# A change to a kernel

A Trainium2 kernel in Tile. Each change is traced through the code before it is run; then its result is given, and at the end why.

## The inputs

From the reference program:

~~~python
D_MODEL = 2048
BATCH = 1
SEQ = 512
DEPTH = 1
CHUNK = 64
N_META = 16
HEAD_DIM = 128
D_ATTN = D_MODEL // 2
ATTN_HEADS = D_ATTN // HEAD_DIM
POOL_WINDOWS = (2, 4, 8, 16)
N_POOL_GROUPS = len(POOL_WINDOWS)
D_POOL = D_MODEL // 2
POOL_GROUP_DIM = D_POOL // N_POOL_GROUPS
D_FF = 11 * D_MODEL // 4
CONV_WIDTH = 3
Q_BLOCK = 128
EPS = 1e-6
SPLIT_SIZES = (D_ATTN, D_ATTN, D_ATTN, ATTN_HEADS, D_POOL, D_MODEL, D_MODEL)
SPLIT_IDX = tuple(int(i) for i in np.cumsum(SPLIT_SIZES)[:-1])
D_IN = sum(SPLIT_SIZES)
F_OFF = 3 * D_ATTN
kernel_name = 'hybrid_fox_pool_convffn'
_drawn_inputs = setup_inputs
def setup_inputs(seed: int = 0) -> dict:
    key = jax.random.key(seed)
    ks = jax.random.split(key, 18)
    f32 = jnp.float32
    nrm = lambda k, shape, s: jax.random.normal(k, shape, f32) * s
    gain = lambda k, n: jnp.ones((DEPTH, n), f32) + nrm(k, (DEPTH, n), 0.02)
    b_in = nrm(ks[4], (DEPTH, D_IN), 0.02)
    f_bias = jax.random.uniform(ks[5], (DEPTH, ATTN_HEADS), f32, 1.0, 5.0)
    b_in = b_in.at[:, F_OFF:F_OFF + ATTN_HEADS].add(f_bias)
    return {
        'x': nrm(ks[0], (BATCH, SEQ, D_MODEL), 1.0),
        'meta_tokens': nrm(ks[1], (N_META, D_MODEL), 1.0),
        'mix_pre_g': gain(ks[2], D_MODEL),
        'w_in': nrm(ks[3], (DEPTH, D_MODEL, D_IN), D_MODEL ** -0.5),
        'b_in': b_in,
        'w_attn_o': nrm(ks[6], (DEPTH, D_ATTN, D_MODEL), D_ATTN ** -0.5),
        'pool_w': nrm(ks[7], (DEPTH, N_POOL_GROUPS, POOL_GROUP_DIM, POOL_GROUP_DIM), POOL_GROUP_DIM ** -0.5),
        'pool_scale': jnp.ones((DEPTH, D_POOL), f32) + nrm(ks[8], (DEPTH, D_POOL), 0.1),
        'w_pool_o': nrm(ks[9], (DEPTH, D_POOL, D_MODEL), D_POOL ** -0.5),
        'w_out': nrm(ks[10], (DEPTH, D_MODEL, D_MODEL), D_MODEL ** -0.5),
        'mix_post_g': gain(ks[11], D_MODEL),
        'ffn_pre_g': gain(ks[12], D_MODEL),
        'w_ffn_up': nrm(ks[13], (DEPTH, D_MODEL, 2 * D_FF), D_MODEL ** -0.5),
        'ffn_conv_w': nrm(ks[14], (DEPTH, CONV_WIDTH, 2 * D_FF), CONV_WIDTH ** -0.5),
        'ffn_conv_b': nrm(ks[15], (DEPTH, 2 * D_FF), 0.02),
        'w_ffn_down': nrm(ks[16], (DEPTH, D_FF, D_MODEL), D_FF ** -0.5),
        'ffn_post_g': gain(ks[17], D_MODEL),
    }
def setup_inputs(seed=0):
    import zlib
    import numpy as np
    out = dict(_drawn_inputs(seed))
    spreads = {}
    factors = {'mix_pre_g': 2.981,
     'mix_post_g': 3.519,
     'ffn_pre_g': 3.493,
     'ffn_conv_b': 3.475,
     'ffn_post_g': 4.884}
    for name, (base, spread) in spreads.items():
        noise = np.random.default_rng([zlib.crc32(name.encode()), seed]).standard_normal(out[name].shape)
        drawn = base * np.exp(spread * noise) if base else spread * noise
        out[name] = __import__('jax').numpy.asarray(drawn.astype(out[name].dtype))
    for name, factor in factors.items():
        out[name] = (out[name] * factor).astype(out[name].dtype)
    return out
~~~

## The kernel

This version passes the check below. Parts that the changes do not touch are left out, as marked.

~~~python
from contextlib import ExitStack
import concourse.bass as bass
import concourse.tile as tile
from concourse import mybir
from concourse._compat import with_exitstack
F32 = mybir.dt.float32
F32R = mybir.dt.float32r
AF = mybir.ActivationFunctionType
OP = mybir.AluOpType
AX = mybir.AxisListType
PSUM = bass.MemoryType.PSUM
DRAM = bass.MemoryType.DRAM
RAW, HI, LO = 6, 4, 4
NOUT = 6
P = 128
D = 2048
KT = D // P
META = 16
SEQ = 512
L = META + SEQ
T0 = META - 2
NT = L - T0
NA = 258
NB = 256
HB = T0 + NA
H = 8
DFF = 5632
FT = DFF // P
GRP = 4
NG = FT // GRP
EPS = 1e-6
NEG = -1e30
SCALE = P ** -0.5
C_BIN = 0
C_G = [64, 80, 96, 112]
C_W = 128
C_B = C_W + 3 * 88
C_PS = C_B + 88
C_BF = C_PS + 8
C_N = C_BF + 1
def f32(ap):
    return ap.bitcast(F32)
@with_exitstack
def block(ctx, tc, xT, win, wf, wao, wpw, wpo, wout, wup, wdn, consts, out):
    nc = tc.nc
    ctx.enter_context(tc.manual_schedule())
    act, dve, pool, pe = nc.scalar, nc.vector, nc.gpsimd, nc.tensor
    cp = ctx.enter_context(tc.tile_pool(name="const", bufs=1))
    fp = ctx.enter_context(tc.tile_pool(name="act", bufs=68))
    wp = ctx.enter_context(tc.tile_pool(name="wts", bufs=2))
    sp = ctx.enter_context(tc.tile_pool(name="small", bufs=4))
    pp = ctx.enter_context(tc.tile_pool(name="psum", bufs=2, space=PSUM))
    dp = ctx.enter_context(tc.tile_pool(name="dram", bufs=1, space=DRAM))
    def F(name, dt=F32, n=L):
        return fp.tile([P, n], dt, name=name, tag="F")
    def mm_ps(name):
        return pp.tile([P, 1024], F32, name=name, tag="mm", bufs=3)
    def s_ps(name):
        return pp.tile([P, 512], F32, name=name, tag="s", bufs=2)
    cs = cp.tile([P, C_N], F32, name="cs")
    def col(i, n=1):
        return cs[:, i:i + n]
    order = []
    for h in range(H):
        order += [("in", h), ("in", 8 + h), ("in", 16 + h)]
    LAG = 4
# ... lines 67 to 73 left out
    for i in range(16 + LAG2):
        if i < 16:
            order.append(("in", 48 + i))
        if i == 0:
            order.append(("pw",))
        if i >= LAG2 and (i - LAG2) % 2 == 0:
            order.append(("po", (i - LAG2) // 2))
    out_steps = [(i, (0,)) for i in (0, 1)] + [(i, (0, 1)) for i in range(2, NOUT)]
    out_steps += [(i, (0,)) for i in range(NOUT, KT)] + [(i, (1,)) for i in (0, 1, *range(NOUT, KT))]
    order += [("out", i) for i, _ in out_steps]
    NH = 5
    ups = lambda f0, f1: [("up", s * FT + f) for f in range(f0, f1) for s in (0, 1)]
    order += ups(0, NH) * 2
    for g in range(NG):
        if g + 1 < NG:
            order += ups(max(NH, (g + 1) * GRP), (g + 2) * GRP)
        order += [("dn", g, m) for m in range(4)]
    srcs = {
        "in": lambda m: win[m], "ao": lambda c: wao[c], "pw": lambda: wpw, "po": lambda c: wpo[c],
        "out": lambda m: wout[m], "up": lambda m: wup[m], "dn": lambda g, m: wdn[g, m],
    }
    raws, ready = [], []
    at = {"load": 0, "conv": 0, "use": 0}
    NL = 2 * len(order)
    def load_next():
        n = at["load"]
        if n < NL:
            key = order[n // 2]
            raw = wp.tile([P, 1024], F32, name="wraw", tag="wraw", bufs=RAW)
            c = 1024 * (n % 2)
            nc.sync.dma_start(raw, srcs[key[0]](*key[1:])[:, c:c + 1024])
            raws.append(raw)
            at["load"] += 1
    def convert_next(copy=act.copy):
        n = at["conv"]
        if n < NL - 8:
            if n == at["load"]:
                load_next()
            raw = raws[n]
            raws[n] = None
            hi = wp.tile([P, 1024], F32R, name="whi", tag="whi", bufs=HI)
            lo = wp.tile([P, 1024], F32R, name="wlo", tag="wlo", bufs=LO)
            copy(hi, raw)
            dve.tensor_tensor(lo, raw, f32(hi), op=OP.subtract)
            ready.append((hi, lo))
            at["conv"] += 1
    def weights(*key, ahead=1):
        n = at["use"]
        assert order[n] == key, (order[n], key)
        at["use"] += 1
        while at["conv"] < min(NL - 8, 2 * n + 2 + (2 if ahead else -1)):
            convert_next()
        while at["load"] < min(NL, 2 * n + 2 + 2 * ahead + RAW):
            load_next()
        def w(t):
            if t >= 8 and ahead:
                while at["conv"] < min(NL - 8, 2 * n + 5):
                    convert_next()
            c = P * (t % 8)
            hi, lo = ready[2 * n + t // 8]
            return hi[:, c:c + P], lo[:, c:c + P]
        return w
    def last_weights(i):
        at["quarter"] = at.get("quarter", 2 * NL - 2 * 4 * 2)
        while at["quarter"] < min(2 * NL, 2 * NL - 16 + i + 5):
            q = at["quarter"]
            raw = raws[q // 2][:, 512 * (q % 2):512 * (q % 2 + 1)]
            hi, lo = F("dh", F32R, 512), F("dl", F32R, 512)
            split(raw, hi, lo)
            last_w.append((hi, lo))
            at["quarter"] += 1
            while at["load"] < min(NL, q // 2 + 1 + RAW):
                load_next()
        return last_w[i]
    last_w = []
    class Side:
        def __init__(self):
            self.gens, self.wait = [], 0.0
        def add(self, gen):
            self.gens.append(gen)
        def tick(self, us):
            if self.gens:
                self.wait -= us
            while self.gens and self.wait <= 0:
                try:
                    self.wait += next(self.gens[0])
                except StopIteration:
                    self.gens.pop(0)
        def finish(self):
            while self.gens:
                self.wait = 0.0
                self.tick(0.0)
    side = Side()
    def split(src, hi, lo):
        act.copy(hi, src)
        dve.tensor_tensor(lo, src, f32(hi), op=OP.subtract)
    def mm3(parts, nk, w, x):
        us = sum(3 * (xs.stop - xs.start) / 2330.0 for _, xs in parts)
        for k in range(nk):
            wh, wl = w(k)
            xh, xl = x(k)
            for j, (a, b) in enumerate(((wh, xh), (wh, xl), (wl, xh))):
                for po, xs in parts:
                    pe.matmul(po, a, b[:, xs], start=k == 0 and j == 0, stop=k == nk - 1 and j == 2)
            side.tick(us)
    ones = cp.tile([P, P], F32, name="ones")
    pool.memset(ones, 1.0)
    ident = cp.tile([P, P], F32, name="ident")
    pool.affine_select(ident, ones, [[1, P]], OP.is_equal, 0.0, base=0, channel_multiplier=-1)
    def rstd_from(accs, dst, n, ps=None):
        if ps is None:
            ps, c0 = s_ps("ps_rs"), 0
            parts = [(slice(0, n), slice(0, n))]
        else:
            c0, parts = 248, FULL
        for po, c in parts:
            for j, t in enumerate(accs):
                pe.matmul(ps[:, po], ones, t[:, c], start=j == 0, stop=j == len(accs) - 1)
        a, s = F("rs_a", n=n), F("rs_s", n=n)
        dve.tensor_scalar(a, ps[:, c0:c0 + n], 1.0 / D, EPS, op0=OP.mult, op1=OP.add)
        act.activation(s, a, AF.Sqrt)
        dve.reciprocal(dst, s)
        dve.tensor_tensor(s, a, dst, op=OP.mult)
        dve.scalar_tensor_tensor(s, s, -0.5, dst, op0=OP.mult, op1=OP.mult)
        dve.scalar_tensor_tensor(dst, s, 1.5, dst, op0=OP.add, op1=OP.mult)
    FULL = [(slice(248, 512), slice(0, 264)), (slice(512, 776), slice(264, 528))]
    TAIL = [(slice(254, 512), slice(T0, HB)), (slice(512, 768), slice(HB, L))]
    wfr = cp.tile([P, KT * H + KT], F32, name="wfr")
# ... lines 202 to 209 left out
    warm = sp.tile([P, 1], F32, name="warm", bufs=1)
    dve.memset(warm, 0.0)
    act.activation(warm, warm, AF.Identity)
    wf_s2 = [wp.tile([P, 8, P], F32R, name="wf_s", tag="wlo", bufs=LO) for _ in range(2)]
# ... lines 214 to 216 left out
    def split_f(t):
        src = wfr3[:, 8 * t:8 * t + 8]
        act.copy(wf_s2[t][:, :, 0:H], src)
        dve.tensor_tensor(wf_s2[t][:, :, 32:32 + H], src, f32(wf_s2[t][:, :, 0:H]), op=OP.subtract)
# ... lines 221 to 223 left out
    sq = {}
    def square_sum(k):
        if k >= 2:
            (pool if k % 2 else dve).tensor_tensor(xacc[k % 2], xacc[k % 2], sq.pop(k), op=OP.add)
# ... lines 228 to 262 left out
    rstd = cp.tile([P, L], F32, name="rstd")
    c_dram = dp.tile([H, L], F32, name="c_dram")
    ccol = cp.tile([P, 4, H], F32, name="ccol")
    ccol2 = cp.tile([2, H], F32, name="ccol2")
    cmeta = cp.tile([2, H, META], F32, name="cmeta")
    def norm_x():
        dve.tensor_tensor(xacc[0], xacc[0], xacc[1], op=OP.add)
        yield 8.0
        rstd_from(xacc[:1], rstd, L, mm_ps("ps_rs"))
# ... lines 272 to 278 left out
        act.activation(fx, fx, AF.Identity, bias=cs[:H, C_BF:C_BF + 1])
        act.activation(fa, fx, AF.Abs)
        yield 2.0
        act.activation(fa, fa, AF.Exp, scale=-1.0)
# ... lines 283 to 308 left out
    def proj(name, w, full):
        ps = mm_ps(name)
        parts = FULL if full else TAIL
        mm3([(ps[:, po], xs) for po, xs in parts], KT, w, lambda k: (xh[k], xl[k]))
        return ps[:, 248:776] if full else ps[:, 254:768]
    vmeta = cp.tile([P, H, META], F32, name="vmeta")
    ah, al = [None] * H, [None] * H
    s2 = cp.tile([2, H, META], F32, name="s2")
    def qkv(h):
        r = {}
        def evac(nm, base, full, ps):
            cols = slice(0, L) if full else slice(T0, L)
            b = col(C_BIN + base + h)
# ... lines 322 to 333 left out
        for nm, base, full in (("q", 0, False), ("k", 8, True), ("v", 16, True)):
# ... lines 335 to 345 left out
    def crow_load(h):
        crow = F("crow")
        nc.gpsimd.dma_start(crow, c_dram[h:h + 1, :].to_broadcast([P, L]))
        return crow
    def normalise(s, st, nk):
        dve.reciprocal(st[:, 3:4], st[:, 2:3])
        dve.tensor_scalar(s[:, :nk], s[:, :nk], st[:, 3:4], None, op0=OP.mult)
    def attention(h, r):
# ... lines 354 to 359 left out
        vmh = sp.tile([META, P], F32R, name="vmh", bufs=2)
        vml = sp.tile([META, P], F32R, name="vml", bufs=2)
# ... lines 362 to 375 left out
        for i in (3, 2, 1, 0):
# ... lines 377 to 382 left out
                ps = s_ps("ps")
# ... lines 384 to 394 left out
            st = sp.tile([P, 4], F32, name="st", bufs=6)
# ... lines 396 to 419 left out
        mh, ml = F("pth", F32R, SEQ), F("ptl", F32R, SEQ)
# ... lines 421 to 433 left out
    def meta_queries():
        d2 = cp.tile([2, H, META], F32, name="d2")
        dve.tensor_tensor(d2, ccol2.unsqueeze(2).to_broadcast([2, H, META]), cmeta, op=OP.subtract)
        dve.scalar_tensor_tensor(s2, s2, SCALE, d2, op0=OP.mult, op1=OP.add)
        pool.affine_select(s2, s2, [[0, H], [-1, META]], OP.is_ge, NEG, base=T0, channel_multiplier=1)
        m2 = cp.tile([2, H], F32, name="m2")
        z2 = cp.tile([2, H], F32, name="z2")
        dve.reduce_max(m2, s2, axis=AX.X)
        dve.tensor_tensor(s2, s2, m2.unsqueeze(2).to_broadcast([2, H, META]), op=OP.subtract)
        act.activation(s2, s2, AF.Exp)
        dve.reduce_sum(z2, s2, axis=AX.X)
        dve.reciprocal(z2, z2)
        dve.tensor_tensor(s2, s2, z2.unsqueeze(2).to_broadcast([2, H, META]), op=OP.mult)
        mask = cp.tile([P, H, 2], F32, name="mask")
        m1 = cp.tile([P, H, 2], F32, name="m1")
        on = ones[:, :16].rearrange("p (h q) -> p h q", q=2)
# ... lines 450 to 454 left out
        bd = cp.tile([P, H, 2], F32, name="bd")
        dve.tensor_tensor(bd, pt[:, :2].unsqueeze(1).to_broadcast([P, H, 2]), mask, op=OP.mult)
        vm = cp.tile([P, P], F32, name="vm")
# ... lines 458 to 466 left out
    def last_attention(h, r):
        yield from attention(h, r)
        yield from meta_queries()
# ... lines 470 to 473 left out
    def gate(name, m):
        return gate_act(proj(name, weights("in", m), False), m)
    def gate_act(ps, m):
        t = F("gt")
        dve.tensor_tensor(t[:, T0:], ps, rstd[:, T0:], op=OP.mult)
        act.activation(t[:, T0:], t[:, T0:], AF.Sigmoid, bias=col(C_BIN + m))
        return t
    def half_proj(name, w, i, xs_h, xs_l):
        ps = mm_ps(name)
        mm3([(ps[:, po], xs) for po, xs in TAIL], 8, lambda k: w(8 * (i % 2) + k), lambda k: (xs_h[k], xs_l[k]))
        return ps[:, 254:768]
    mp, sig = [], {}
    for i in range(16 + LAG):
        if i < 16:
            sig[i] = gate("pga", 32 + i)
        if i >= LAG:
            j = i - LAG
            if j == 0:
                side.finish()
            if j % 2 == 0:
                w = weights("ao", j // 2)
            ps = half_proj("pao", w, j, ah, al)
            m = sig.pop(j)
            dve.tensor_tensor(m[:, T0:], m[:, T0:], ps, op=OP.mult)
            mp.append(m)
    yh, yl = [], []
    dh, dl = {}, {}
    def pool_out(g, w):
        for a in range(2):
            ps = mm_ps("py")
            mm3([(ps[:, po], xs) for po, xs in TAIL], 2, lambda k: w(4 * g + 2 * a + k),
                lambda k: (dh[2 * g + k], dl[2 * g + k]))
            s = col(C_PS + 2 * g + a)
            hi, lo = F("yh", F32R), F("yl", F32R)
            act.activation(hi[:, T0:], ps[:, 254:768], AF.Identity, scale=s)
            dve.scalar_tensor_tensor(lo[:, T0:], ps[:, 254:768], s, f32(hi[:, T0:]), op0=OP.mult, op1=OP.subtract)
            yh.append(hi)
            yl.append(lo)
    for j in range(8):
        ps = proj("pu", weights("in", 24 + j), True)
        u, d = F("u"), F("d")
        win_ = 2 << (j // 2)
        dve.tensor_tensor(u, ps, rstd, op=OP.mult)
        act.activation(u, u, AF.Identity, bias=col(C_BIN + 24 + j))
        a, sh, v = u, 1, 0
        while sh < win_:
# ... lines 520 to 526 left out
            a, sh = b, sh * 2
        dve.scalar_tensor_tensor(d[:, T0:], a[:, T0:], 1.0 / win_, u[:, T0:], op0=OP.mult, op1=OP.subtract)
        if win_ == 16:
            dve.scalar_tensor_tensor(d[:, T0:T0 + 1], a[:, T0:T0 + 1], 1.0 / (T0 + 1), u[:, T0:T0 + 1],
                                     op0=OP.mult, op1=OP.subtract)
        dh[j], dl[j] = F("dh", F32R), F("dl", F32R)
        split(d[:, T0:], dh[j][:, T0:], dl[j][:, T0:])
    HALF = [(0, NA, T0), (NA, NB, HB)]
    mh, ml = [None] * KT, [None] * KT
    def split_m(e, ks):
        o, n, c = HALF[e]
        for k in ks:
            if e == 0:
                mh[k], ml[k] = F("mh", F32R), F("ml", F32R)
            split(mp[k][:, c:c + n], mh[k][:, c:c + n], ml[k][:, c:c + n])
    for i in range(16 + LAG2):
        if i < 16:
            ps = proj("pgp", weights("in", 48 + i), False)
            if i == 0:
                w = weights("pw")
                for g in range(4):
                    pool_out(g, w)
            sig[i] = gate_act(ps, 48 + i)
        if i >= LAG2:
            j = i - LAG2
            if j % 2 == 0:
                w = weights("po", j // 2)
            ps = half_proj("ppo", w, j, yh, yl)
            t = sig.pop(j)
            dve.tensor_tensor(t[:, T0:], t[:, T0:], ps, op=OP.mult)
            dve.tensor_tensor(mp[j][:, T0:], mp[j][:, T0:], t[:, T0:], op=OP.add)
        if i >= 16:
            split_m(0, range(14) if i == 16 else (14, 15))
    def split_m_later():
        for k in range(KT):
            yield 1.0
            split_m(1, [k])
    side.add(split_m_later())
    r_dram = dp.tile([KT, P, SEQ], F32, name="r_dram")
    hb = [[], []]
    rs2 = rstd[:, T0:]
    mix = [[None] * KT for _ in range(2)]
    macc = [None, None]
    def mixer_out(i, es):
        w = weights("out", i)
        if len(es) == 2:
            big = mm_ps("pw2")
            pss = [big[:, 254:512], big[:, 512:768]]
        else:
            pss = [s_ps("pw")[:, :HALF[es[0]][1]]]
        mm3([(ps, slice(HALF[e][2], HALF[e][2] + HALF[e][1])) for e, ps in zip(es, pss)], KT, w,
            lambda k: (mh[k], ml[k]))
        for e, ps in zip(es, pss):
            n = HALF[e][1]
            t = mix[e][i] = F("mix", n=NA)
            act.copy(t[:, :n], ps)
            sq = F("sq2", n=NA)
            act.activation(sq[:, :n], ps, AF.Square)
            if macc[e] is None:
                macc[e] = sq
            else:
                dve.tensor_tensor(macc[e][:, :n], macc[e][:, :n], sq[:, :n], op=OP.add)
    def mixer_norm(e, mix, acc, pace):
        o, n, c = HALF[e]
        yield 4.0
        rs1, acc2 = F("rs1", n=NA), F("acc3", n=NA)
        xs = [None] * (KT + 3)
        def x_load(i):
            if i < KT:
                xs[i] = F("x2", n=NA)
                nc.sync.dma_start(xs[i][:, :n], xT[i][:, c:c + n])
        for i in range(3):
            x_load(i)
        rstd_from([acc], rs1[:, :n], n)
        rows = []
        for i in range(KT + 2):
            yield pace
            if i < KT:
                t = mix[i]
                dve.scalar_tensor_tensor(t[:, :n], t[:, :n], col(C_G[1] + i), rs1[:, :n], op0=OP.mult, op1=OP.mult)
            if i >= 2:
                p, hl, g, sq = rows[i - 2]
                dve.scalar_tensor_tensor(hl[:, NA:NA + n], p[:, :n], g, f32(hl[:, :n]), op0=OP.mult, op1=OP.subtract)
                if i > 2:
                    pool.tensor_tensor(acc2[:, :n], acc2[:, :n], sq[:, :n], op=OP.add)
                rows[i - 2] = None
            if i < KT:
                pool.tensor_tensor(t[:, :n], t[:, :n], xs[i][:, :n], op=OP.add)
                xs[i] = None
                x_load(i + 3)
                rows.append((t, F("h2", F32R, 516), col(C_G[2] + i), F("sq3", n=NA) if i else acc2))
                s = max(c, META)
                nc.sync.dma_start(r_dram[i][:, s - META:c + n - META], t[:, s - c:n])
            if 1 <= i <= KT:
                p, hl, g, sq = rows[i - 1]
                act.activation(hl[:, :n], p[:, :n], AF.Identity, scale=g)
                act.activation(sq[:, :n], p[:, :n], AF.Square)
                hb[e].append(hl)
        yield 3.0
        rstd_from([acc2], rs2[:, o:o + n], n)
    for n, (i, es) in enumerate(out_steps):
        mixer_out(i, es)
        if n == KT - 1:
            side.finish()
            side.add(mixer_norm(0, mix[0], macc[0], 2.7))
    side.finish()
    side.add(mixer_norm(1, mix[1], macc[1], 2.1))
    yacc = [None] * KT
    def combine(zg, zv, f, acts):
        v, g = F("cv", n=SEQ), F("cv", n=SEQ)
        ms = ((zg, g, f), (zv, v, FT + f))
        for z, a, m in ms:
            act.activation(a, z[:, 2:NT], AF.Identity, scale=col(C_W + 2 * 88 + m), bias=col(C_B + m))
        yield 1.5
        for z, a, m in ms:
            dve.scalar_tensor_tensor(a, z[:, 1:NT - 1], col(C_W + 88 + m), a, op0=OP.mult, op1=OP.add)
        for z, a, m in ms:
            dve.scalar_tensor_tensor(a, z[:, 0:SEQ], col(C_W + m), a, op0=OP.mult, op1=OP.add)
        act.activation(g, g, AF.Gelu_apprx_tanh)
        yield 2.0
        dve.tensor_tensor(g, g, v, op=OP.mult)
        yield 0.7
        hi, lo = F("fh", F32R, SEQ), F("fl", F32R, SEQ)
        split(g, hi, lo)
        acts.append((hi, lo))
        yield 0.1
    def up_half(e, m, z):
        o, n, c = HALF[e]
        w = weights("up", m)
        ps = s_ps("pu0")
        mm3([(ps[:, :n], slice(0, n))], KT, w,
            lambda k: (hb[e][k][:, :n], hb[e][k][:, NA:NA + n]))
        dve.tensor_tensor(z[:, o:o + n], ps[:, :n], rs2[:, o:o + n], op=OP.mult)
    def up_full(m):
        w = weights("up", m)
        ps = mm_ps("pup")
        for k in range(KT):
            wh, wl = w(k)
            for j in range(3):
                a = (wh, wh, wl)[j]
                b = (0, NA, 0)[j]
                for e, (o, n, c) in enumerate(HALF):
                    pe.matmul(ps[:, 254 + o:254 + o + n], a, hb[e][k][:, b:b + n],
                              start=k == 0 and j == 0, stop=k == KT - 1 and j == 2)
            side.tick(3 * NT / 2330.0)
        z = F("z")
        dve.tensor_tensor(z[:, :NT], ps[:, 254:768], rs2, op=OP.mult)
        return z
    acts = [[] for _ in range(NG)]
    def up_group(g):
        for f in range(max(NH, g * GRP), (g + 1) * GRP):
            zg, zv = up_full(f), up_full(FT + f)
            side.add(combine(zg, zv, f, acts[g]))
    zs = {}
    for e in range(2):
        if e == 1:
            side.finish()
        for f in range(NH):
            for m in (f, FT + f):
                if e == 0:
                    zs[m] = F("z")
                up_half(e, m, zs[m])
            if e == 1:
                side.add(combine(zs.pop(f), zs.pop(FT + f), f, acts[f // GRP]))
    def down(g, m4, xs, c0, n, sink):
        w = weights("dn", g, m4)
        for a in range(4):
            ps = s_ps("pd") if a % 2 else mm_ps("pdm")
            mm3([(ps[:, :n], slice(c0, c0 + n))], GRP, lambda k: w(4 * a + k), lambda k: xs[k])
            sink(4 * m4 + a, ps[:, :n])
    def accumulate(i, ps):
        if yacc[i] is None:
            yacc[i] = F("yacc", n=SEQ)
            act.copy(yacc[i], ps)
        else:
            dve.tensor_tensor(yacc[i], yacc[i], ps, op=OP.add)
    for g in range(NG - 1):
        up_group(g + 1)
        assert len(acts[g]) == GRP
        for m4 in range(4):
            down(g, m4, acts[g], 0, SEQ, accumulate)
        acts[g] = None
    side.finish()
    def final(c0, accs, rr):
        yield 4.0
        rs3 = F("rs3", n=256)
        rstd_from(accs, rs3, 256)
        ys = [yacc[i][:, c0:c0 + 256] for i in range(KT)]
        def scale(eng, i):
            if c0:
                eng.tensor_tensor(ys[i], ys[i], rs3, op=OP.mult)
            else:
                dve.scalar_tensor_tensor(ys[i], ys[i], col(C_G[3] + i), rs3, op0=OP.mult, op1=OP.mult)
        def add_out(eng, i):
            eng.tensor_tensor(ys[i], ys[i], rr[i // 2][:, 256 * (i % 2):256 * (i % 2) + 256], op=OP.add)
            nc.sync.dma_start(out[i][:, c0:c0 + 256], ys[i])
        for i in range(0, KT - 1, 3):
            for f in (scale, add_out):
                for j, eng in enumerate((dve, dve, pool) if c0 else (dve, pool, pool)):
                    f(eng, i + j)
            yield 2.2
        for f in (scale, add_out):
            f(dve, KT - 1)
    act.activation(warm, warm, AF.Sqrt)
    wl_ = [None] * KT
    for e in range(2):
        c0 = 256 * e
        acc = F("acc4", n=256)
        accs, todo = [acc], []
        def square(i, y):
            sq = F("sq4", n=256) if i else acc
            act.activation(sq, y, AF.Square)
            if e:
                act.activation(y, y, AF.Identity, scale=col(C_G[3] + i))
            if i >= KT - 3:
                accs.append(sq)
            elif i:
                (dve if i % 2 else pool).tensor_tensor(acc, acc, sq, op=OP.add)
        for i in range(KT):
# ... lines 746 to 749 left out
            mm3([(ps[:, :256], slice(c0, c0 + 256))], GRP,
                lambda k: (wh[:, P * k:P * (k + 1)], wl[:, P * k:P * (k + 1)]), lambda k: acts[NG - 1][k])
            y = yacc[i][:, c0:c0 + 256]
            dve.tensor_tensor(y, y, ps[:, :256], op=OP.add)
            todo.append((i, y))
            if i >= 2:
                square(*todo.pop(0))
        for t in todo:
            square(*t)
        rr = []
        for i in range(0, KT, 2):
            rr.append(F("rr", n=SEQ))
            nc.sync.dma_start(rr[-1].rearrange("p (a n) -> p a n", a=2),
                              r_dram[i:i + 2, :, c0:c0 + 256].rearrange("a p n -> p a n"))
        side.add(final(c0, accs, rr))
    side.finish()
_ORDER = ["xT", "win", "wf", "wao", "wpw", "wpo", "wout", "wup", "wdn", "consts"]
def _arrange(inputs):
    import numpy as np
    a = {k: np.asarray(v) for k, v in inputs.items()}
    r = np.concatenate([a["meta_tokens"], a["x"][0]], axis=0)
    w_in, b_in = a["w_in"][0], a["b_in"][0]
    cols = np.r_[0:3072, 3080:8200]
    def stationary(w):
        k, m = w.shape
        return w.reshape(k // P, P, m // P, P).transpose(2, 1, 0, 3)
    def pairs(w):
        s = stationary(w)
        return s.reshape(s.shape[0] // 2, 2, P, s.shape[2], P).transpose(0, 2, 1, 3, 4)
    def vec(v):
        return v.reshape(-1, P).T
    wd = a["w_ffn_down"][0].reshape(NG, GRP, P, 4, 4, P).transpose(0, 3, 2, 4, 1, 5)
    bf = np.zeros((P, 1), b_in.dtype)
    bf[:H, 0] = b_in[3072:3080]
    consts = np.concatenate(
        [vec(b_in[cols])] + [vec(a[n]) for n in ("mix_pre_g", "mix_post_g", "ffn_pre_g", "ffn_post_g")]
        + [vec(a["ffn_conv_w"][0][j]) for j in range(3)] + [vec(a["ffn_conv_b"][0]), vec(a["pool_scale"][0]), bf],
        axis=1)
    pw = np.stack([stationary(a["pool_w"][0][g]).transpose(1, 0, 2, 3) for g in range(4)])
    res = {
        "xT": r.T.reshape(KT, P, L),
        "win": stationary(w_in[:, cols]).reshape(64, P, 2048),
        "wf": np.concatenate([w_in[:, 3072:3080].reshape(KT, P, H).transpose(1, 0, 2).reshape(P, KT * H),
                              vec(a["mix_pre_g"][0])], axis=1),
        "wao": pairs(a["w_attn_o"][0]).reshape(8, P, 2048),
        "wpw": pw.transpose(1, 0, 2, 3, 4).reshape(P, 2048),
        "wpo": pairs(a["w_pool_o"][0]).reshape(8, P, 2048),
        "wout": stationary(a["w_out"][0]).reshape(KT, P, 2048),
        "wup": stationary(a["w_ffn_up"][0]).reshape(2 * FT, P, 2048),
        "wdn": wd.reshape(NG, 4, P, 2048),
        "consts": consts,
    }
    return {k: np.ascontiguousarray(v) for k, v in res.items()}
def kernel(**inputs):
# ... lines 804 to 808 left out
    args = [nc.dram_tensor(n, arrays[n].shape, F32, kind="ExternalInput").ap() for n in _ORDER]
    out = nc.dram_tensor("out", (KT, P, SEQ), F32, kind="ExternalOutput").ap()
# ... lines 811 to 816 left out
~~~

## The check

Each version is built for the chip and then run in the instruction-level simulator with its race detector on. The run must end, and the outputs must be finite and agree with the reference within bounds. A version can fail by a data race, a semaphore race, a deadlock, NaN or inf, wrong values, a read of memory that it has not written, or a refusal by the build. The simulator fills memory that was never written with NaN and refuses most reads of bytes that still belong to an earlier tile. Tile gives a tile its slot at its first write; tiles of one tag take their slots in the order in which the code first writes them, while other ready work may be reordered; a deadlock over slots is found when the kernel is built.

## Change 1, to the kernel above

~~~diff
--- before.py
+++ after.py
@@ -10,7 +10,8 @@
 AX = mybir.AxisListType
 PSUM = bass.MemoryType.PSUM
 DRAM = bass.MemoryType.DRAM
-RAW, HI, LO = 6, 4, 4
+RAW, HI, LO = 8, 4, 4
+LOOK = 3
 NOUT = 6
 P = 128
 D = 2048
@@ -23,12 +24,14 @@
 NA = 258
 NB = 256
 HB = T0 + NA
+H2 = L - NA
 H = 8
 DFF = 5632
 FT = DFF // P
 GRP = 4
 NG = FT // GRP
 EPS = 1e-6
+NF = 62
 NEG = -1e30
 SCALE = P ** -0.5
 C_BIN = 0
@@ -46,7 +49,7 @@
     ctx.enter_context(tc.manual_schedule())
     act, dve, pool, pe = nc.scalar, nc.vector, nc.gpsimd, nc.tensor
     cp = ctx.enter_context(tc.tile_pool(name="const", bufs=1))
-    fp = ctx.enter_context(tc.tile_pool(name="act", bufs=68))
+    fp = ctx.enter_context(tc.tile_pool(name="act", bufs=NF))
     wp = ctx.enter_context(tc.tile_pool(name="wts", bufs=2))
     sp = ctx.enter_context(tc.tile_pool(name="small", bufs=4))
     pp = ctx.enter_context(tc.tile_pool(name="psum", bufs=2, space=PSUM))
@@ -81,69 +84,140 @@
     out_steps = [(i, (0,)) for i in (0, 1)] + [(i, (0, 1)) for i in range(2, NOUT)]
     out_steps += [(i, (0,)) for i in range(NOUT, KT)] + [(i, (1,)) for i in (0, 1, *range(NOUT, KT))]
     order += [("out", i) for i, _ in out_steps]
-    NH = 5
+    NH = 6
     ups = lambda f0, f1: [("up", s * FT + f) for f in range(f0, f1) for s in (0, 1)]
     order += ups(0, NH) * 2
-    for g in range(NG):
-        if g + 1 < NG:
-            order += ups(max(NH, (g + 1) * GRP), (g + 2) * GRP)
-        order += [("dn", g, m) for m in range(4)]
+    order += [("pair", f) for f in range(NH, FT)]
+    order += [("dn", g, m) for g in range(NG) for m in range(4)]
     srcs = {
         "in": lambda m: win[m], "ao": lambda c: wao[c], "pw": lambda: wpw, "po": lambda c: wpo[c],
         "out": lambda m: wout[m], "up": lambda m: wup[m], "dn": lambda g, m: wdn[g, m],
     }
-    raws, ready = [], []
-    at = {"load": 0, "conv": 0, "use": 0}
-    NL = 2 * len(order)
+    loads, units, base = [], [], []
+    for key in order:
+        base.append(len(units))
+        if key[0] == "pair":
+            at0 = len(loads)
+            for m in (key[1], FT + key[1]):
+                loads += [(wup[m], 0), (wup[m], 1024)]
+            units += [(i, at0) for i in ("11", "12", "S2", "S1", "S3", "S4", "22")]
+        else:
+            for c in (0, 1024):
+                units.append(("", len(loads)))
+                loads.append((srcs[key[0]](*key[1:]), c))
+    raws, ready, sums = {}, {}, {}
+    at = {"load": 0, "conv": 0, "use": 0, "live": 0}
+    NU = len(units)
+    NL = len(loads)
     def load_next():
         n = at["load"]
         if n < NL:
-            key = order[n // 2]
+            src, c = loads[n]
             raw = wp.tile([P, 1024], F32, name="wraw", tag="wraw", bufs=RAW)
-            c = 1024 * (n % 2)
-            nc.sync.dma_start(raw, srcs[key[0]](*key[1:])[:, c:c + 1024])
-            raws.append(raw)
+            nc.sync.dma_start(raw, src[:, c:c + 1024])
+            raws[n] = raw
             at["load"] += 1
+            at["live"] += 1
+    def raw_of(n):
+        while at["load"] <= n:
+            load_next()
+        return raws.get(n)
+    def drop(n):
+        del raws[n]
+        at["live"] -= 1
+    def load_ahead():
+        n = at["conv"]
+        spare = 0 if sums or not any(kind for kind, _ in units[n:n + 12]) else 2
+        while at["load"] < NL and at["live"] < RAW - spare:
+            load_next()
+    def unit_source(kind, n):
+        if kind == "":
+            return raw_of(n), lambda: drop(n)
+        a11, a12, a21, a22 = (raw_of(n + i) for i in range(4))
+        if kind == "11":
+            return a11, lambda: None
+        if kind == "12":
+            return a12, lambda: None
+        if kind == "22":
+            return a22, lambda: drop(n + 3)
+        if kind == "S2":
+            s1, s2 = (wp.tile([P, 1024], F32, name="wsum", tag="wraw", bufs=RAW) for _ in range(2))
+            at["live"] += 2
+            sums.update(s1=s1, s2=s2)
+            dve.tensor_tensor(s1, a21, a22, op=OP.add)
+            dve.tensor_tensor(s2, s1, a11, op=OP.subtract)
+            return s2, lambda: None
+        if kind == "S1":
+            def done():
+                at["live"] -= 1
+            return sums["s1"], done
+        if kind == "S3":
+            dve.tensor_tensor(a21, a11, a21, op=OP.subtract)
+            def done():
+                drop(n)
+                drop(n + 2)
+            return a21, done
+        s2 = sums["s2"]
+        dve.tensor_tensor(s2, a12, s2, op=OP.subtract)
+        def done():
+            drop(n + 1)
+            at["live"] -= 1
+            sums.clear()
+        return s2, done
     def convert_next(copy=act.copy):
         n = at["conv"]
-        if n < NL - 8:
-            if n == at["load"]:
-                load_next()
-            raw = raws[n]
-            raws[n] = None
+        if n < NU - 8:
+            kind, first = units[n]
+            raw, done = unit_source(kind, first)
             hi = wp.tile([P, 1024], F32R, name="whi", tag="whi", bufs=HI)
             lo = wp.tile([P, 1024], F32R, name="wlo", tag="wlo", bufs=LO)
             copy(hi, raw)
             dve.tensor_tensor(lo, raw, f32(hi), op=OP.subtract)
-            ready.append((hi, lo))
+            ready[n] = (hi, lo)
+            done()
             at["conv"] += 1
+    def prepare(n):
+        while at["conv"] < min(NU - 8, n):
+            convert_next()
     def weights(*key, ahead=1):
         n = at["use"]
         assert order[n] == key, (order[n], key)
         at["use"] += 1
-        while at["conv"] < min(NL - 8, 2 * n + 2 + (2 if ahead else -1)):
-            convert_next()
-        while at["load"] < min(NL, 2 * n + 2 + 2 * ahead + RAW):
-            load_next()
+        u = base[n]
+        prepare(u + 2 + (2 if ahead else -1))
+        if ahead:
+            load_ahead()
         def w(t):
             if t >= 8 and ahead:
-                while at["conv"] < min(NL - 8, 2 * n + 5):
-                    convert_next()
+                prepare(u + 5)
+                load_ahead()
             c = P * (t % 8)
-            hi, lo = ready[2 * n + t // 8]
+            hi, lo = ready[u + t // 8]
             return hi[:, c:c + P], lo[:, c:c + P]
         return w
+    def pair_weights(f):
+        n = at["use"]
+        assert order[n] == ("pair", f), (order[n], f)
+        at["use"] += 1
+        u = base[n]
+        def unit(i):
+            prepare(u + i + 1 + LOOK)
+            load_ahead()
+            hi, lo = ready[u + i]
+            return lambda k: (hi[:, P * k:P * (k + 1)], lo[:, P * k:P * (k + 1)])
+        return unit
     def last_weights(i):
-        at["quarter"] = at.get("quarter", 2 * NL - 2 * 4 * 2)
+        at["quarter"] = at.get("quarter", 2 * NL - 16)
         while at["quarter"] < min(2 * NL, 2 * NL - 16 + i + 5):
             q = at["quarter"]
-            raw = raws[q // 2][:, 512 * (q % 2):512 * (q % 2 + 1)]
+            raw = raw_of(q // 2)[:, 512 * (q % 2):512 * (q % 2 + 1)]
             hi, lo = F("dh", F32R, 512), F("dl", F32R, 512)
             split(raw, hi, lo)
             last_w.append((hi, lo))
             at["quarter"] += 1
-            while at["load"] < min(NL, q // 2 + 1 + RAW):
-                load_next()
+            if q % 2:
+                drop(q // 2)
+            load_ahead()
         return last_w[i]
     last_w = []
     class Side:
@@ -167,14 +241,15 @@
     def split(src, hi, lo):
         act.copy(hi, src)
         dve.tensor_tensor(lo, src, f32(hi), op=OP.subtract)
-    def mm3(parts, nk, w, x):
+    def mm3(parts, nk, w, x, more=False):
         us = sum(3 * (xs.stop - xs.start) / 2330.0 for _, xs in parts)
         for k in range(nk):
             wh, wl = w(k)
             xh, xl = x(k)
             for j, (a, b) in enumerate(((wh, xh), (wh, xl), (wl, xh))):
                 for po, xs in parts:
-                    pe.matmul(po, a, b[:, xs], start=k == 0 and j == 0, stop=k == nk - 1 and j == 2)
+                    pe.matmul(po, a, b[:, xs], start=k == 0 and j == 0 and not more,
+                              stop=k == nk - 1 and j == 2)
             side.tick(us)
     ones = cp.tile([P, P], F32, name="ones")
     pool.memset(ones, 1.0)
@@ -531,14 +606,15 @@
                                      op0=OP.mult, op1=OP.subtract)
         dh[j], dl[j] = F("dh", F32R), F("dl", F32R)
         split(d[:, T0:], dh[j][:, T0:], dl[j][:, T0:])
-    HALF = [(0, NA, T0), (NA, NB, HB)]
+    HALF = [(0, NA, T0), (H2 - T0, NA, H2)]
     mh, ml = [None] * KT, [None] * KT
     def split_m(e, ks):
         o, n, c = HALF[e]
         for k in ks:
             if e == 0:
                 mh[k], ml[k] = F("mh", F32R), F("ml", F32R)
-            split(mp[k][:, c:c + n], mh[k][:, c:c + n], ml[k][:, c:c + n])
+            s = slice(c + 2 * e, c + n)
+            split(mp[k][:, s], mh[k][:, s], ml[k][:, s])
     for i in range(16 + LAG2):
         if i < 16:
             ps = proj("pgp", weights("in", 48 + i), False)
@@ -563,76 +639,115 @@
             split_m(1, [k])
     side.add(split_m_later())
     r_dram = dp.tile([KT, P, SEQ], F32, name="r_dram")
+    h_dram = dp.tile([2, KT, P, NA], F32, name="h_dram")
+    act_dram = dp.tile([FT, P, SEQ], F32, name="act_dram")
     hb = [[], []]
-    rs2 = rstd[:, T0:]
     mix = [[None] * KT for _ in range(2)]
     macc = [None, None]
     def mixer_out(i, es):
         w = weights("out", i)
         if len(es) == 2:
             big = mm_ps("pw2")
-            pss = [big[:, 254:512], big[:, 512:768]]
+            pss = [big[:, :NA], big[:, 512:512 + NA]]
         else:
-            pss = [s_ps("pw")[:, :HALF[es[0]][1]]]
-        mm3([(ps, slice(HALF[e][2], HALF[e][2] + HALF[e][1])) for e, ps in zip(es, pss)], KT, w,
+            pss = [s_ps("pw")[:, :NA]]
+        mm3([(ps, slice(HALF[e][2], HALF[e][2] + NA)) for e, ps in zip(es, pss)], KT, w,
             lambda k: (mh[k], ml[k]))
         for e, ps in zip(es, pss):
-            n = HALF[e][1]
-            t = mix[e][i] = F("mix", n=NA)
-            act.copy(t[:, :n], ps)
+            if mix[e][i] is None:
+                both = F("mix", n=2 * NA)
+                mix[e][i & ~1], mix[e][i | 1] = both[:, :NA], both[:, NA:]
+            act.copy(mix[e][i], ps)
             sq = F("sq2", n=NA)
-            act.activation(sq[:, :n], ps, AF.Square)
+            act.activation(sq, ps, AF.Square)
             if macc[e] is None:
                 macc[e] = sq
             else:
-                dve.tensor_tensor(macc[e][:, :n], macc[e][:, :n], sq[:, :n], op=OP.add)
-    def mixer_norm(e, mix, acc, pace):
+                dve.tensor_tensor(macc[e], macc[e], sq, op=OP.add)
+    def mixer_norm(e, mix, acc, pace, pace2):
         o, n, c = HALF[e]
         yield 4.0
-        rs1, acc2 = F("rs1", n=NA), F("acc3", n=NA)
+        rs1, rs2, acc2 = F("rs1", n=NA), F("rs2", n=NA), F("acc3", n=NA)
         xs = [None] * (KT + 3)
         def x_load(i):
             if i < KT:
                 xs[i] = F("x2", n=NA)
-                nc.sync.dma_start(xs[i][:, :n], xT[i][:, c:c + n])
+                nc.sync.dma_start(xs[i], xT[i][:, c:c + n])
         for i in range(3):
             x_load(i)
-        rstd_from([acc], rs1[:, :n], n)
-        rows = []
+        rstd_from([acc], rs1, n)
+        sqs = [None] * KT
+        skip = 2 * e or META - T0
         for i in range(KT + 2):
             yield pace
             if i < KT:
                 t = mix[i]
-                dve.scalar_tensor_tensor(t[:, :n], t[:, :n], col(C_G[1] + i), rs1[:, :n], op0=OP.mult, op1=OP.mult)
-            if i >= 2:
-                p, hl, g, sq = rows[i - 2]
-                dve.scalar_tensor_tensor(hl[:, NA:NA + n], p[:, :n], g, f32(hl[:, :n]), op0=OP.mult, op1=OP.subtract)
-                if i > 2:
-                    pool.tensor_tensor(acc2[:, :n], acc2[:, :n], sq[:, :n], op=OP.add)
-                rows[i - 2] = None
+                dve.scalar_tensor_tensor(t, t, col(C_G[1] + i), rs1, op0=OP.mult, op1=OP.mult)
+            if i > 2:
+                (dve if i % 2 else pool).tensor_tensor(acc2, acc2, sqs[i - 2], op=OP.add)
             if i < KT:
-                pool.tensor_tensor(t[:, :n], t[:, :n], xs[i][:, :n], op=OP.add)
+                pool.tensor_tensor(t, t, xs[i], op=OP.add)
                 xs[i] = None
                 x_load(i + 3)
-                rows.append((t, F("h2", F32R, 516), col(C_G[2] + i), F("sq3", n=NA) if i else acc2))
-                s = max(c, META)
-                nc.sync.dma_start(r_dram[i][:, s - META:c + n - META], t[:, s - c:n])
+                nc.sync.dma_start(r_dram[i][:, c + skip - META:c + n - META], t[:, skip:])
             if 1 <= i <= KT:
-                p, hl, g, sq = rows[i - 1]
-                act.activation(hl[:, :n], p[:, :n], AF.Identity, scale=g)
-                act.activation(sq[:, :n], p[:, :n], AF.Square)
+                sqs[i - 1] = F("sq3", n=NA) if i > 1 else acc2
+                act.activation(sqs[i - 1], mix[i - 1], AF.Square)
+        yield 2.0
+        rstd_from([acc2], rs2, n)
+        for i in range(KT + 1):
+            yield pace2
+            if i:
+                hl = hb[e][i - 1]
+                dve.tensor_tensor(hl[:, NA:], mix[i - 1], f32(hl[:, :NA]), op=OP.subtract)
+            if i < KT:
+                t = mix[i]
+                dve.scalar_tensor_tensor(t, t, col(C_G[2] + i), rs2, op0=OP.mult, op1=OP.mult)
+                hl = F("h2", F32R, 2 * NA)
+                act.copy(hl[:, :NA], t)
+                nc.sync.dma_start(h_dram[e, i], t)
                 hb[e].append(hl)
-        yield 3.0
-        rstd_from([acc2], rs2[:, o:o + n], n)
     for n, (i, es) in enumerate(out_steps):
         mixer_out(i, es)
         if n == KT - 1:
             side.finish()
-            side.add(mixer_norm(0, mix[0], macc[0], 2.7))
+            side.add(mixer_norm(0, mix[0], macc[0], 2.2, 2.0))
     side.finish()
-    side.add(mixer_norm(1, mix[1], macc[1], 2.1))
+    side.add(mixer_norm(1, mix[1], macc[1], 1.8, 1.5))
+    HK = KT // 2
+    ts = {}
+    def sums_of_h():
+        for k in range(HK):
+            t13, t24 = F("t13", n=2 * NA), F("t24", n=2 * NA)
+            for t, parts in ((t13, ((0, k), (1, k))), (t24, ((1, HK + k), (0, HK + k)))):
+                for j, (e, i) in enumerate(parts):
+                    nc.sync.dma_start(t[:, NA * j:NA * (j + 1)], h_dram[e, i])
+            yield 4.0
+            b11, b12, b22, b21 = t13[:, :NA], t13[:, NA:], t24[:, :NA], t24[:, NA:]
+            dve.tensor_tensor(b11, b12, b11, op=OP.subtract)
+            dve.tensor_tensor(b12, b22, b12, op=OP.subtract)
+            h13, l13 = F("h13", F32R, 2 * NA), F("l13", F32R, 2 * NA)
+            act.copy(h13, t13)
+            dve.tensor_tensor(b22, b22, b11, op=OP.subtract)
+            dve.tensor_tensor(b21, b21, b22, op=OP.subtract)
+            h24, l24 = F("h24", F32R, 2 * NA), F("l24", F32R, 2 * NA)
+            act.copy(h24, t24)
+            yield 1.5
+            dve.tensor_tensor(l13, t13, f32(h13), op=OP.subtract)
+            dve.tensor_tensor(l24, t24, f32(h24), op=OP.subtract)
+            for name, h, l, j in (("T1", h13, l13, 0), ("T3", h13, l13, 1), ("T2", h24, l24, 0), ("T4", h24, l24, 1)):
+                ts[name, k] = h[:, NA * j:NA * (j + 1)], l[:, NA * j:NA * (j + 1)]
+            yield 1.5
+    def h_block(e, k):
+        hl = hb[e][k]
+        return hl[:, :NA], hl[:, NA:]
+    BLOCKS = {
+        "11": lambda k: h_block(0, k), "21": lambda k: h_block(0, HK + k), "22": lambda k: h_block(1, HK + k),
+        "T1": lambda k: ts["T1", k], "T2": lambda k: ts["T2", k],
+        "T3": lambda k: ts["T3", k], "T4": lambda k: ts["T4", k],
+    }
     yacc = [None] * KT
-    def combine(zg, zv, f, acts):
+    def combine(zg, zv, f):
         v, g = F("cv", n=SEQ), F("cv", n=SEQ)
         ms = ((zg, g, f), (zv, v, FT + f))
         for z, a, m in ms:
@@ -643,51 +758,72 @@
         for z, a, m in ms:
             dve.scalar_tensor_tensor(a, z[:, 0:SEQ], col(C_W + m), a, op0=OP.mult, op1=OP.add)
         act.activation(g, g, AF.Gelu_apprx_tanh)
-        yield 2.0
+        yield 2.5
         dve.tensor_tensor(g, g, v, op=OP.mult)
-        yield 0.7
-        hi, lo = F("fh", F32R, SEQ), F("fl", F32R, SEQ)
-        split(g, hi, lo)
-        acts.append((hi, lo))
+        nc.sync.dma_start(act_dram[f], g)
         yield 0.1
     def up_half(e, m, z):
-        o, n, c = HALF[e]
         w = weights("up", m)
-        ps = s_ps("pu0")
-        mm3([(ps[:, :n], slice(0, n))], KT, w,
-            lambda k: (hb[e][k][:, :n], hb[e][k][:, NA:NA + n]))
-        dve.tensor_tensor(z[:, o:o + n], ps[:, :n], rs2[:, o:o + n], op=OP.mult)
-    def up_full(m):
-        w = weights("up", m)
-        ps = mm_ps("pup")
-        for k in range(KT):
-            wh, wl = w(k)
-            for j in range(3):
-                a = (wh, wh, wl)[j]
-                b = (0, NA, 0)[j]
-                for e, (o, n, c) in enumerate(HALF):
-                    pe.matmul(ps[:, 254 + o:254 + o + n], a, hb[e][k][:, b:b + n],
-                              start=k == 0 and j == 0, stop=k == KT - 1 and j == 2)
-            side.tick(3 * NT / 2330.0)
-        z = F("z")
-        dve.tensor_tensor(z[:, :NT], ps[:, 254:768], rs2, op=OP.mult)
-        return z
-    acts = [[] for _ in range(NG)]
-    def up_group(g):
-        for f in range(max(NH, g * GRP), (g + 1) * GRP):
-            zg, zv = up_full(f), up_full(FT + f)
-            side.add(combine(zg, zv, f, acts[g]))
+        ps = s_ps("pu0")[:, :NA]
+        mm3([(ps, slice(0, NA))], KT, w, lambda k: h_block(e, k))
+        act.copy(z[:, NA * e:NT], ps[:, 2 * e:]) if e else act.copy(z[:, :NA], ps)
+    def snap(src):
+        t = sp.tile([P, NA], F32, name="snap", tag="snap", bufs=4)
+        act.copy(t, src)
+        return t
+    def up_pair(f, late=None):
+        unit = pair_weights(f)
+        big = mm_ps("pup")
+        a, c, b = big[:, :NA], big[:, 512:512 + NA], s_ps("pub")[:, :NA]
+        zg, zv = F("z"), F("z")
+        def product(i, ps, block, more=False):
+            mm3([(ps, slice(0, NA))], HK, unit(i), BLOCKS[block], more)
+        product(0, a, "11")
+        p1 = snap(a)
+        product(1, b, "21")
+        if late:
+            side.add(late)
+        product(2, a, "T2", True)
+        dve.tensor_tensor(zg[:, :NA], p1, b, op=OP.add)
+        u2 = snap(a)
+        product(3, c, "T1")
+        p5 = snap(c)
+        product(4, a, "T3", True)
+        product(5, c, "22", True)
+        dve.tensor_tensor(zv[:, NA:NT], p5[:, 2:], a[:, 2:], op=OP.add)
+        product(6, a, "T4", True)
+        dve.tensor_tensor(zg[:, NA:NT], u2[:, 2:], c[:, 2:], op=OP.add)
+        act.copy(zv[:, :NA], a)
+        side.add(combine(zg, zv, f))
     zs = {}
     for e in range(2):
         if e == 1:
             side.finish()
+            side.add(sums_of_h())
         for f in range(NH):
             for m in (f, FT + f):
                 if e == 0:
                     zs[m] = F("z")
                 up_half(e, m, zs[m])
             if e == 1:
-                side.add(combine(zs.pop(f), zs.pop(FT + f), f, acts[f // GRP]))
+                done = combine(zs.pop(f), zs.pop(FT + f), f)
+                side.gens.insert(0, done) if side.gens else side.add(done)
+    side.finish()
+    acts = [[] for _ in range(NG)]
+    def act_group(g):
+        ys = []
+        for f in range(GRP * g, GRP * (g + 1)):
+            y = F("y", n=SEQ)
+            nc.sync.dma_start(y, act_dram[f])
+            ys.append(y)
+        yield 3.0
+        for y in ys:
+            hi, lo = F("fh", F32R, SEQ), F("fl", F32R, SEQ)
+            split(y, hi, lo)
+            acts[g].append((hi, lo))
+            yield 2.0
+    for f in range(NH, FT):
+        up_pair(f, act_group(0) if f == FT - 1 else None)
     def down(g, m4, xs, c0, n, sink):
         w = weights("dn", g, m4)
         for a in range(4):
@@ -701,7 +837,8 @@
         else:
             dve.tensor_tensor(yacc[i], yacc[i], ps, op=OP.add)
     for g in range(NG - 1):
-        up_group(g + 1)
+        side.finish()
+        side.add(act_group(g + 1))
         assert len(acts[g]) == GRP
         for m4 in range(4):
             down(g, m4, acts[g], 0, SEQ, accumulate)
~~~

### Trace

1. The diff, hunk by hunk.
 - Constants: `RAW` 6→8 (tag wraw), `LOOK`, `H2 = 270`, and `NF = 62`, which replaces 68 as `bufs` of pool "act" (tag F).
 - Order and loader: `NH` 6, "pair" keys, dictionaries `raws`/`ready`/`sums`, a `live` count, and units 11, 12, S2, S1, S3, S4, 22.
 - `weights`, `pair_weights`, `last_weights`: indexed by unit.
 - `mm3`: `more` suppresses `start`.
 - `HALF`: second half is columns 270..527, overlapping the first by two; `split_m` skips those two.
 - `mixer_out`, `mixer_norm`: two mix rows per tile, h scaled by `rs2`, new `h_dram`.
 - `sums_of_h`, `up_pair`: a seven-product block scheme; `combine` writes `act_dram`, `act_group` reads it back. New tag snap, 4 buffers.

2. Is the algebra right? S1=A21+A22, S2=S1−A11, S3=A11−A21, S4=A12−S2. `sums_of_h` gives T1=B12−B11, T3=B22−B12, T2=B22−T1, T4=B21−T2. Then `a` holds P1, then P1+S2·T2 (snapped as `u2`), then +S3·T3, then +A22·T4. `c` holds S1·T1 (snapped as `p5`), then +S4·B22. `zg` left is p1+b = A11·B11+A12·B21. `zg` right is u2+c, `zv` right is p5+a before the last product, `zv` left is the final `a`. With T4 negated relative to the textbook, addition is the correct sign. The algebra closes.

3. PSUM: `a = big[:, :NA]` lies in bank 0 of its tile, `c = big[:, 512:512 + NA]` in bank 1, and `b` in an "s" tile. The Trainium skill's PSUM page says that a first matmul clears bits over its own bank only, so starting `c` leaves the bits of `a` set, and `more=True` adds. Each `tensor_tensor` has one PSUM input (`p1`,`b`; `p5`,`a`; `u2`,`c`), which that page allows. By that page's account of the chip this is sound.

4. Halves: e=0 covers 14..271, e=1 covers 270..527. `split_m(1)` writes 272..527, and columns 270 and 271 come from `split_m(0)`, so every column read is written. r_dram: e=0 `skip` is 2, destination 0..255; e=1 `skip` is 2, destination 256..511. In `z`, `z[:, NA:NT]` takes 256 columns from `[2:]`. Indices agree. `acc2` starts as the square of row 0 at i=1 and takes rows 1..15 at i=3..17.

5. Raw slots: a pair holds four raws, and S2 takes two more. With `spare` 2, loads stop at 6 live, and 6+2=8=RAW. S1 returns one, S3 drops a11 and a21, S4 drops a12 and s2, 22 drops a22. The count returns to zero. The last 8 units are left for `last_weights`, whose quarters 2·NL−16 onwards match the last eight loads.

6. Space: F falls by 6·2112=12672 B; wraw grows by 8192 B; snap adds 4·1056=4224 B (1032 B a tile, padded to a multiple of 32 B). The net is a decrease of 256 B, so space is no issue.

7. Question: does a smaller F pool still hold what the untouched phases keep alive? Start with the pool phase. `proj("pgp", weights("in", 48 + i), False)` reads `xh[k], xl[k]` for all 16 k up to i=15, so 32 tiles of 528 fp32 columns (2112 B) stay live until then. Their allocation is left out, so where they sit must be bounded from the sizes.

8. In the passing version F takes 68·2112=143616 B and the weight tags 14·4096=57344 B, together 200960 B. The Trainium skill's SBUF page gives about 208 KiB usable, which leaves about 12000 B. The printed constants (cs 1956, rstd 2112, wfr 576, ones, ident, vmeta, vm at 512 each and others) use most of that. The 32 tiles need 67584 B, so apart from perhaps one tile they must be F slots.

9. `mp`: each gate tile is `F("gt")`, kept from the first gate loop until `split_m`, 16 tiles. Before `pool_out`, `dh[j], dl[j] = F("dh", F32R), F("dl", F32R)` makes 16 more. At j=7 of the "pu" loop the live set is 32+16+16=64, besides `u`, `d` and the window temporaries. After `pool_out` the 16 are replaced by `yh`/`yl`, all read by "ppo" half projections to the end, so 64 stays, plus the gates in `sig`. That fits in 68; it does not fit in 62.

10. The shortage already appears in the first gate loop. `ah`, `al` are 8+8 tiles with columns up to L, read by every `half_proj("pao", ...)` through j=15. `sig` and `mp` together grow by one tile per i, since `mp.append(m)` keeps the same tile. At i=13 the count is 32+16+14=62. At i=14 `gate` needs slot 63.

11. Can anything release one? `xh`/`xl` are read again by "pu" and "pgp", which come later. `ah`/`al` are last read at j=15, that is i=19, after the gates of i=14 and i=15. `mp` tiles are read much later still. The i=14 gate's first write is a VectorE instruction waiting for a slot. `tc.manual_schedule()` makes VectorE issue its instructions in the order written, so the later evacuations of "mm" PSUM tiles (3 buffers) wait behind it. TensorE then runs out of PSUM tiles before j=15. The wait closes on itself.

12. Could one hidden x tile outside F, or other reuse, save it? One tile would move the failure to i=15 (63 wanted of 62). The pool phase of step 9 wants 64 plus temporaries and gates, so it is short again. The bound in step 8 leaves no room for more.

13. Later phases for comparison: in `up_pair` hb[0] and half of hb[1] make 24, `ts` 32, two current z, two earlier z and two cv, which is 62. That phase is tight but near the new number; the earlier phases are not served by it.

14. Weighing: algebra, indices and raw slots close. The certain fault on any schedule is `bufs=NF` with 62 slots against 64 simultaneously live tiles in the untouched gate and pool phases. The forecast is a slot deadlock, found when the kernel is built. The remaining doubt is the unprinted allocation of `xh`, `xl`, `ah` and `al`.

Verdict before the run: it deadlocks (chance of passing: 8 in 100).

### Result

The version deadlocked.

~~~text
DeadlockException: Deadlock detected!
Tile wraw_6667 (needed by I-6668, InstDMACopy from kernel.py::117) is waiting for a slot of tag 'wraw' (without tag= or offset=, a tile's tag is its name) of pool 'wts' (bufs=8); all of that tag's slots are held by wraw_6219, wraw_6274, wraw_6331, wraw_6391, wraw_6393, wraw_6448, wraw_6555, wraw_6610.
Tile gt_6660 (needed by I-6661, InstTensorTensor from kernel.py::553) is waiting for a slot of tag 'F' of pool 'act' (bufs=62); all of that tag's slots are held by ah_1488, ah_1936, ah_2385, ah_2833, ah_3282, ah_3743, ah_4187, ah_4678, al_1489, al_1937, al_2386, al_2834, al_3283, al_3744, al_4188, al_4679, gt_4389, gt_4554, gt_4730, gt_4868, gt_4980, gt_5154, gt_5316, gt_5490, gt_5652, gt_5826, gt_5988, gt_6162, gt_6324, gt_6498, xh_129, xh_130, xh_131, xh_132, xh_133, xh_134, xh_135, xh_136, xh_137, xh_138, xh_139, xh_140, xh_141, xh_142, xh_143, xh_144, xl_145, xl_146, xl_147, xl_148, xl_149 [cut]
If the tiles on a line above must be live at the same time, raise bufs= for their tag or give some of them another tag.
  line 948, in kernel: with tile.TileContext(nc) as tc:
~~~

## Why change 1 failed

Another version passed the same check. Against the failing version (the hunks that bear on the fault; 4 others are left out):

~~~diff
--- before.py
+++ after.py
@@ -32,6 +32,7 @@
 NG = FT // GRP
 EPS = 1e-6
 NF = 62
+NSP = 10
 NEG = -1e30
 SCALE = P ** -0.5
 C_BIN = 0
@@ -558,6 +559,14 @@
         mm3([(ps[:, po], xs) for po, xs in TAIL], 8, lambda k: w(8 * (i % 2) + k), lambda k: (xs_h[k], xs_l[k]))
         return ps[:, 254:768]
     mp, sig = [], {}
+    mp_dram = dp.tile([NSP, P, NT], F32, name="mp_dram")
+    def mp_load(j):
+        if j < NSP:
+            mp[j] = F("mpl")
+            nc.sync.dma_start(mp[j][:, T0:], mp_dram[j])
+    def mp_store(j):
+        if j < NSP:
+            nc.sync.dma_start(mp_dram[j], mp[j][:, T0:])
     for i in range(16 + LAG):
         if i < 16:
             sig[i] = gate("pga", 32 + i)
@@ -571,6 +580,7 @@
             m = sig.pop(j)
             dve.tensor_tensor(m[:, T0:], m[:, T0:], ps, op=OP.mult)
             mp.append(m)
+            mp_store(j)
     yh, yl = [], []
     dh, dl = {}, {}
     def pool_out(g, w):
@@ -616,6 +626,7 @@
             s = slice(c + 2 * e, c + n)
             split(mp[k][:, s], mh[k][:, s], ml[k][:, s])
     for i in range(16 + LAG2):
+        mp_load(i)
         if i < 16:
             ps = proj("pgp", weights("in", 48 + i), False)
             if i == 0:
@@ -631,8 +642,14 @@
             t = sig.pop(j)
             dve.tensor_tensor(t[:, T0:], t[:, T0:], ps, op=OP.mult)
             dve.tensor_tensor(mp[j][:, T0:], mp[j][:, T0:], t[:, T0:], op=OP.add)
-        if i >= 16:
-            split_m(0, range(14) if i == 16 else (14, 15))
+            mp_store(j)
+        if i == 16:
+            for k in range(NSP):
+                mp_load(k)
+            split_m(0, range(NSP, 14))
+            split_m(0, range(NSP))
+        if i == 17:
+            split_m(0, (14, 15))
     def split_m_later():
         for k in range(KT):
             yield 1.0
~~~

The rule comes from the message: a tile needing a first write waits until some tile of its tag is released, and `bufs=NF` gives tag F 62 slots. In the gate loop, `xh` and `xl` (32 tiles) stay live for the "pu" and "pgp" projections, and `ah` and `al` (16 tiles) are read by every "pao" half projection. Each `gate` adds a `gt` that `mp.append(m)` keeps. The printed holders are 8 `ah`, 8 `al`, 14 `gt`, 16 `xh` and the start of `xl`. The cut remainder must bring `xl` to 16, since 8+8+14+16+16 = 62. The fifteenth gate, `gt_6660` at i=14, finds no slot. The last readers of `ah`/`al` come later, at i=19. `wraw_6667` is likely stuck because the conversions that free raw tiles queue behind that VectorE write.

The passing kernel had 68 slots against the 64 wanted at i=15. The repair keeps 62: `mp_store(j)` writes the first `NSP = 10` tiles to `mp_dram` right after `mp.append(m)`, ending their use there, and `mp_load` brings them back under "mpl". By i=14 ten gates have been stored, so slots come free. Adding the pool branch stores them again, and `split_m` runs after the reload. This shortens the lifetimes, so it cures the shortage.

On a chip. The build stops while the instructions are being ordered, so no program exists and nothing reaches a chip.

The trace in hindsight. Step 1 has one slip, without effect on the forecast: it lists `last_weights` as indexed by unit, but the code indexes it by the quarters of step 5, each half a load. Step 10 decided it: "At i=14 `gate` needs slot 63", and the message shows fourteen `gt` holders with a fifteenth waiting. Steps 7 and 8 rested on left-out allocations of `xh` and `xl`, bounded from sizes, and step 10 took `ah` and `al` as F tiles; the holder list confirms all four names. Step 11 expected "TensorE then runs out of PSUM tiles", whereas the printed waiters are `wraw` and `gt`, so that link is unconfirmed; `wraw` was not foreseen. Step 9's pool shortage (32+16+16 = 64) was not run; the passing version stores ten `mp` tiles, which leaves 54. The algebra of step 2 and the accumulation of step 3 are not tested by this build.

To carry over. When a change lowers `bufs` of a shared tag to suit a new late phase, recount the live tiles of that tag in every untouched earlier phase, iteration by iteration, including tiles kept in lists for later.
